# A change to a kernel

A Trainium2 kernel in raw Bass. Each change is traced through the code before it is run; then its result is given, and at the end why.

## The inputs

From the reference program:

~~~python
D_MODEL = 1024
BATCH = 1
SEQ = 512
DEPTH = 2
MIX_WIDTH = D_MODEL
HEAD_DIM = 64
N_HEADS_DIFF = MIX_WIDTH // (4 * HEAD_DIM)
N_HEADS_FOX = MIX_WIDTH // (2 * HEAD_DIM)
DIFF_WIDTH = N_HEADS_DIFF * 2 * HEAD_DIM
FOX_WIDTH = N_HEADS_FOX * HEAD_DIM
IN_WIDTH = 3 * DIFF_WIDTH + 3 * FOX_WIDTH + N_HEADS_FOX
ROT_DIM = HEAD_DIM // 4
ROPE_THETA = 500000.0
Q_BLOCK = 128
D_FF = ((8 * D_MODEL // 3 + 255) // 256) * 256
EPS = 1e-6
NEG_INF = -1e30
DEPTH_2 = 1
SB_HEADS = 8
SB_HEAD_DIM = 64
SB_WIDTH = SB_HEADS * SB_HEAD_DIM
HG_HEADS = 4
HG_KEY_DIM = 128
HG_VAL_DIM = 128
HG_KEY_WIDTH = HG_HEADS * HG_KEY_DIM
HG_WIDTH = HG_HEADS * HG_VAL_DIM
HG_CHUNK = 64
MIX_WIDTH_2 = SB_WIDTH + HG_WIDTH
FFN_HIDDEN = -(-8 * D_MODEL // (3 * 256)) * 256
IN_SIZES = (SB_WIDTH, SB_WIDTH, SB_WIDTH, HG_KEY_WIDTH, HG_KEY_WIDTH,
            HG_WIDTH, HG_WIDTH, D_MODEL, D_MODEL)
IN_WIDTH_2 = sum(IN_SIZES)
_drawn_inputs = setup_inputs
def setup_inputs(seed=0):
    out = dict(first_inputs(seed))
    for name, value in second_inputs(seed + 1).items():
        if name != "x":
            out[name + "_2"] = value
    return out
def setup_inputs(seed=0):
    import zlib
    import numpy as np
    out = dict(_drawn_inputs(seed))
    spreads = {}
    factors = {'norm1_g_2': 8.0,
     'q_norm_g_2': 26.425,
     'k_norm_g_2': 27.515,
     'lb_table_2': 8.0,
     'hg_norm_g_2': 8.0,
     'norm2_g_2': 7.617}
    for name, (base, spread) in spreads.items():
        noise = np.random.default_rng([zlib.crc32(name.encode()), seed]).standard_normal(out[name].shape)
        drawn = base * np.exp(spread * noise) if base else spread * noise
        out[name] = __import__('jax').numpy.asarray(drawn.astype(out[name].dtype))
    for name, factor in factors.items():
        out[name] = (out[name] * factor).astype(out[name].dtype)
    return out
~~~

## The kernel

This version passes the check below. Parts that the changes do not touch are left out, as marked.

~~~python
import math
from contextlib import ExitStack
import numpy as np
import concourse.bass as bass
from concourse import mybir
F32 = mybir.dt.float32
F32R = mybir.dt.float32r
BF16 = mybir.dt.bfloat16
I32 = mybir.dt.int32
ALU = mybir.AluOpType
ACT = mybir.ActivationFunctionType
AX = mybir.AxisListType
P = 128
SEQ = 512
D = 1024
DEPTH = 2
T = SEQ // P
KD = D // P
CW = 512
F = 2816
KF = F // P
HD = 64
NEG = -1.0e30
EPS = 1e-6
ROT = 8
THETA = 500000.0
LAM_INIT = [0.8 - 0.6 * math.exp(-0.3 * l) for l in range(DEPTH)]
R = 4
LO_PIECES = 4
VECTOR_ROWS = [8, 8, 8, 8, 8, 4, 4, 1, 1, 1]
# ... lines 31 to 37 stand in the diff
TWO_PI = []
_rest = 2 * math.pi
for _bits in (6, 6, 6):
    _e = math.floor(math.log2(_rest)) - _bits + 1
    _part = math.floor(_rest / 2.0 ** _e) * 2.0 ** _e
    TWO_PI.append(_part)
# ... lines 44 to 47 left out
def shape_constants():
    s = np.arange(P)[:, None]
    t = np.arange(P)[None, :]
    sums = [s <= t]
    pairs = [s == t]
    for level in range(LEVELS):
# ... lines 54 to 56 left out
        sums.append(same & np.where(right, s <= t, s > t))
        pairs.append(right & (((s >> level) & 1) == 0) & ((s >> (level + 1)) == (t >> (level + 1))))
    sums += [s > t, s < t, s >= 0 * t]
    return {
        "identity": np.eye(P, dtype=np.float32),
        "causal": np.where(t > s, np.float32(NEG), np.float32(0)),
        "sums": np.stack(sums, 1).astype(np.float32),
# ... lines 64 to 70 left out
CLASSIC = 2
# ... lines 72 to 76 left out
HALF = SEQ // 2
# ... lines 78 to 90 left out
SET0 = {}
_a, _b = 0, 0
for _name, _n in STAGES:
    SET0[_name] = (_a, _b)
# ... lines 95 to 127 left out
def build(nc, x, positions, attn_pre_g, w_in, forget_bias, lam_q1, lam_k1, lam_q2, lam_k2, diff_sub_g,
# ... lines 129 to 132 left out
    with ctx:
        def sb(name, shape, dt=F32, scope=ctx):
            return scope.enter_context(nc.sbuf_tensor(name, shape, dt))
        def sem(name):
            return ctx.enter_context(nc.semaphore(name))
# ... lines 138 to 146 left out
        ident = sb("ident", [P, P])
# ... lines 148 to 167 left out
        mixc = sb("mixc", [P, 8])
# ... lines 169 to 195 left out
        R2 = sb("R2", [P, 28672])
        def at1(a, *dims):
            return view(R1, a, dims)
        def at2(a, *dims):
            return view(R2, a, dims)
# ... lines 201 to 213 left out
        for n, name in enumerate(("S2", "S1", "S4")):
            s_hi[name], s_lo[name] = view(UR, 2048 * n, (4, HALF)), view(UR, 2048 * n + 1024, (4, HALF))
        s_f = {name: view(UF, 3072 + 2048 * n + 1024, (4, HALF)) for n, name in enumerate(("S2", "S1", "S4"))}
# ... lines 217 to 223 left out
        LO_SLOT = {LO_A: (0, B11), LO_C: (2, t_24), LO_B: (1, t_3), LO_D: (3, B21), LO_E: (4, B22), LO_A2: (0, t_1), LO_B2: (1, t_24)}
# ... lines 225 to 232 left out
        KA = at2(2048, T, CW)
        MIX = XN
        VA = at2(4096, T, CW)
        QB = at2(6160, T, CW)
        KB = at2(8208, T, CW)
# ... lines 238 to 244 stand in the diff
        rot = at2(16560, 4, T, ROT * 8)
        QBT = at1(0, 4, SEQ)
        KBT = at1(2048, 4, SEQ)
        decay = at2(18608, T, P)
        decay_r = at2r(18608, T, P)
# ... lines 250 to 284 left out
        lam_in = at2(13600, DEPTH * 4, HD)
        lam_s = at2(14112, 8)
        lam_t = at2(14120, DEPTH * 2, HD)
        PS = ctx.enter_context(nc.psum_tensor("PS", [P, 8, 512], F32))
        x_in = [sem(f"x_in{t}") for t in range(T)]
        const_in = sem("const_in")
        gain_in = sem("gain_in")
        raw_in = [sem(f"raw_in{r}") for r in range(R)]
        up_in = [sem(f"up_in{r}") for r in range(R)]
        hi_ready, lo_ready, w_used = sem("hi_ready"), sem("lo_ready"), sem("w_used")
        evac = [sem("evac0"), sem("evac1")]
        xn_ready, ts_mm, ts_hi, ts_lo = sem("xn_ready"), sem("ts_mm"), sem("ts_hi"), sem("ts_lo")
        x_ready, sq_done, ss_ready, y0_ready = sem("x_ready"), sem("sq_done"), sem("ss_ready"), sem("y0_ready")
        yg_done, tile_done, half_sq, base_ready = (
            sem(n) for n in ("yg_done", "tile_done", "half_sq", "base_ready"))
        silu_done, h_mul, h_hi, h_lo = sem("silu_done"), sem("h_mul"), sem("h_hi"), sem("h_lo")
        unit_in = [sem("unit_in0"), sem("unit_in1")]
        xf_made, s_made, s_hi_done, s_lo_done = sem("xf_made"), sem("s_made"), sem("s_hi_done"), sem("s_lo_done")
        t_made, u_hi, u_lo, u_used = sem("t_made"), sem("u_hi"), sem("u_lo"), sem("u_used")
        p1_copied, u2_copied, p7_out, c22_done, c21_done, sg1_done, sg2_done = (
            sem(n) for n in ("p1_copied", "u2_copied", "p7_out", "c22_done", "c21_done", "sg1_done", "sg2_done"))
        trig_done, lam_dots, lam_exps = sem("trig_done"), sem("lam_dots"), sem("lam_exps")
        fw_done, first_in, gain_mm, gain_done = sem("fw_done"), sem("first_in"), sem("gain_mm"), sem("gain_done")
        rows_in, rows_mm, rows_done = sem("rows_in"), sem("rows_mm"), sem("rows_done")
        dve_step, act_step, pool_step = sem("dve_step"), sem("act_step"), sem("pool_step")
# ... lines 310 to 315 stand in the diff
        out_done = sem("out_done")
        lb_max, lb_exp = sem("lb_max"), sem("lb_exp")
        sig_done, qk_copied, qk_sq, log_done, f_sum, key_done = (sem(n) for n in ("sig_done", "qk_copied", "qk_sq", "log_done", "f_sum", "key_done"))
        oh_sq, hg_rstd = sem("oh_sq"), sem("hg_rstd")
        z_mm, l_done, sp_done, rest_mm, arg_done, w_exp, w_mask, av_mm, av_ev = (
            sem(n) for n in ("z_mm", "l_done", "sp_done", "rest_mm", "arg_done", "w_exp", "w_mask", "av_mm", "av_ev"))
        e_mm, e_exp, after_mm, after_exp, qe_done, ke_done, a_mm, a_sum, ket_mm, ket_ev, kv_mm, state_done, oh_mm, oh_ev = (
            sem(n) for n in ("e_mm", "e_exp", "after_mm", "after_exp", "qe_done", "ke_done", "a_mm", "a_sum", "ket_mm",
                             "ket_ev", "kv_mm", "state_done", "oh_mm", "oh_ev"))
        in2_tile, in2_ev, lf_mm, lf_act, lf_dve, gate_sig = (
            sem(n) for n in ("in2_tile", "in2_ev", "lf_mm", "lf_act", "lf_dve", "gate_sig"))
        gate_tile = sem("gate_tile")
        a_read, joined, diff_sq, diff_rstd = sem("a_read"), sem("joined"), sem("diff_sq"), sem("diff_rstd")
        y_sb_done, final_ready = sem("y_sb_done"), sem("final_ready")
# ... lines 330 to 361 left out
        TILED = ["out0", "down0", "out1", "down1", "out2", "down2"]
        def wait_tile(engine, stage, t):
            if t < T - 1:
                engine.wait_ge(tile_done, (T - 1) * TILED.index(stage) + t + 1)
            else:
                engine.wait_ge(w_used, 4 * (LAP0[stage] + LAPS[stage]))
# ... lines 368 to 380 stand in the diff
            items2 += [(QS[:, :, cols], P, [q[:, h, :] for q in QST], one_head[:, :]), (KS[:, :, cols], P, KST[:, h, :], qkg[:, 1:2])]
        units1 = [("diff", (h, m), i) for h in range(4) for i in range(T) for m in range(2)]
        units1 += [("fox", (2 * pair + m, m), i) for pair in range(4) for i in range(T) for m in range(2)]
        has_output = [not (kind == "diff" and m == 0) for kind, (h, m), i in units1]
        def outputs(u):
            return sum(has_output[:u + 1])
        def joins(u):
            return sum(1 for kind, (h, m), i in units1[:u + 1] if kind == "diff" and m == 1)
# ... lines 389 to 409 left out
        def _(sp):
# ... lines 411 to 413 left out
            def load_lap(stage, lap, chunk, lap3, slots=range(R)):
                row = P * sum(sum(lap_subs(stage, before)) for before in range(lap3))
                for r, subs in enumerate(lap_subs(stage, lap3)):
                    rows = slice(row, row + subs * P)
# ... lines 418 to 423 left out
                    elif stage == "branch2":
# ... lines 425 to 444 left out
            def load_units(stage):
                gate, up = weights[stage]
                for n in range(UNITS):
                    g = UNITS * FFN_AT[stage] + n
                    cols = slice((CLASSIC + n) * HALF, (CLASSIC + n + 1) * HALF)
                    for half in range(2):
# ... lines 451 to 455 left out
                        rows = slice(half * 4 * P, half * 4 * P + 4 * P)
                        for m, w in enumerate((gate, up)):
                            sp.dma_start(raw_k[:, 4 * half:4 * half + 4, m * HALF:(m + 1) * HALF],
                                         w[rows, cols].rearrange("(k p) n -> p k n", p=P)).then_inc(unit_in[half], 16)
# ... lines 460 to 468 left out
            for v, rows in zip(vectors, VECTOR_ROWS):
                sp.dma_start(const_rows[row:row + rows, :], v.rearrange("(k p) -> k p", p=P)).then_inc(rows_in, 16)
                row += rows
            for v in (q_norm_g_2[0], k_norm_g_2[0]):
                for n in range(2):
                    sp.dma_start(const_rows[row:row + 1, HD * n:HD * n + HD], v.unsqueeze(0)).then_inc(rows_in, 16)
# ... lines 475 to 486 left out
            for dst, src in loads:
                sp.dma_start(dst, src, allow_slow_non_contiguous=True).then_inc(const_in, 16)
# ... lines 489 to 515 left out
        def _(pool):
            def lo_slot(lap, r):
                pool.wait_ge(hi_ready, 4 * lap + r + 1)
                for n in range(LO_PIECES):
                    cols = slice(n % 2 * (CW // 2), n % 2 * (CW // 2) + CW // 2)
# ... lines 521 to 602 left out
        def _(act):
# ... lines 604 to 622 left out
            def transposed_hi(stage, late=R, ks=range(KD)):
                ts = TS_OF[stage]
                for k in ks:
# ... lines 626 to 628 left out
                    nc.scalar.activation(xt_hi[:, k, :], PS[:, turn_bank(stage) + k % 4, :], ACT.Copy,
                                         scale=gcol[:, ts, k:k + 1]).then_inc(ts_hi, 1)
            def half_hi(stage, half, ks):
                ts = TS_OF[stage]
                for k in ks:
                    act.wait_ge(ts_mm, TS0[stage] + KD * half + (k | 1) + 1)
                    nc.scalar.activation(xt_hi[:, k, 256 * half:256 * half + 256],
                                         PS[:, half_bank(stage, half, k), k % 2 * 256:k % 2 * 256 + 256], ACT.Copy,
                                         scale=gcol[:, ts, k:k + 1]).then_inc(ts_hi, 1)
            def first_root(n, count):
                link(nc.scalar.activation(small[:, 3, 0:n], small[:, 0, 0:n], ACT.Ln, scale=1.0 / count, bias=EPS))
                roots[0] += 1
                nc.scalar.activation(small[:, 1, 0:n], small[:, 3, 0:n], ACT.Exp, scale=-0.5).then_inc(y0_ready, 1)
            def norm_tile(n, t):
# ... lines 643 to 650 left out
                nc.scalar.activation(small[:, 1, t:t + 1], small[:, 3, t:t + 1], ACT.Exp, scale=-0.5).then_inc(y0_ready, 1)
                roots[0] += 1
            def post_tile(stage, n_post, t, junk):
                first = first_set(stage)
                wait_tile(act, stage, t)
                if t == 0:
                    act.wait_ge(evac[first], SET0[stage][first] + 1)
# ... lines 658 to 664 left out
                nc.scalar.activation(small[:, 1, t:t + 1], small[:, 3, t:t + 1], ACT.Exp, scale=-0.5).then_inc(y0_ready, 1)
# ... lines 666 to 682 left out
            for dst, src in ((ident[:, :], identity), (gain_rows, attn_pre_g[0].rearrange("(k p) -> k p", p=P))):
                act.dma_start(dst, src, allow_slow_non_contiguous=True).then_inc(first_in, 16)
# ... lines 685 to 699 left out
            nc.scalar.activation(lam_s[:, 4:8], lam_s[:, 0:4], ACT.Exp).then_inc(lam_exps, 1)
            act.wait_ge(lb_max, 1)
            nc.scalar.activation(lbc[:, 0:2, :], lbc[:, 0:2, :], ACT.Exp).then_inc(lb_exp, 1)
# ... lines 703 to 705 left out
            def turned_out(item, bank):
                src, rows, dst, scale = item
                if not isinstance(dst, list):
                    return nc.scalar.activation(dst, PS[0:rows, bank, :], ACT.Copy, scale=scale)
                for m in range(2):
                    last = nc.scalar.activation(dst[m], PS[:, bank, :], ACT.Copy, scale=scale[:, m:m + 1])
                return last
            def attention1(l):
# ... lines 714 to 720 left out
                link(nc.scalar.activation(fy[:, 1], fy[:, 1], ACT.Exp, scale=-1.0))
                nc.scalar.activation(fy[:, 1], fy[:, 1], ACT.Ln, bias=1.0).then_inc(f_log, 1)
                hi_first(f"out{l}")
                for n, item in enumerate(items1):
                    if n % 2 == 0:
                        act.wait_ge(tr_mm, len(items1) * l + n + 1)
                        turned_out(item, 2 + n % 6).then_inc(tr_act, 1)
                b, bo, bj = len(units1) * l, n_out * l, n_join * l
                for u in range(len(units1) + TURN):
                    v = u - TURN
                    if v >= 0 and has_output[v]:
                        i = units1[v][2]
                        n = outputs(v)
                        act.wait_ge(pt_mm, bo + n)
                        if bo + n > 2:
# ... lines 736 to 741 stand in the diff
                        if u >= PROBS and has_output[u - PROBS]:
                            act.wait_ge(pt_mm, bo + outputs(u - PROBS))
                        elif u >= PROBS:
                            act.wait_ge(joined, bj + joins(u - PROBS + 1))
                        elif l and u == 0:
                            act.wait_ge(pt_mm, bo)
                        if u == COLUMNS_AT:
# ... lines 749 to 755 stand in the diff
                        first_root(16, 2 * HD)
            def product_with_post(stage, n_post, next_stage, junk):
                laps, first = LAPS[stage] // 2, first_set(stage)
                for lap in range(1, laps + 1):
                    hi_lap(stage, LAP0[stage] + lap, lap % laps)
# ... lines 761 to 764 left out
                last.then_inc(evac[first], 1)
# ... lines 766 to 771 left out
            def swiglu(stage, next_stage):
# ... lines 773 to 780 left out
                def unit_hi(n, which):
                    g = UNITS * f + n
                    slot, src = LO_SLOT[which]
# ... lines 784 to 789 left out
                    elif PRODUCTS * g + LO_AFTER[which] > 0:
                        act.wait_ge(u_used, PRODUCTS * g + LO_AFTER[which])
                    nc.scalar.activation(slot_hi[slot], src, ACT.Copy).then_inc(u_hi, 1)
# ... lines 793 to 866 left out
            def turn_side(n):
                if n % 2 == 0:
                    act.wait_ge(tr_mm, 2 * len(items1) + n + 1)
                    turned_out(items2[n], 4 + n % 4).then_inc(tr_act, 1)
                yield
            def sb_side(u):
                v = u - 3
                if 0 <= v < len(units2):
# ... lines 875 to 877 left out
                    nc.scalar.activation(buf, buf, ACT.Exp).then_inc(w_exp, 1)
# ... lines 879 to 910 left out
            def hg_side(u):
# ... lines 912 to 917 left out
                if u < len(hg_units):
# ... lines 919 to 921 left out
                    nc.scalar.activation(hg_e[u % 2][:, 0:LEVELS + 1, :], psum_e, ACT.Exp).then_inc(e_exp, 1)
                yield
                if u < n_states:
                    act.wait_ge(after_mm, u + 1)
                    nc.scalar.activation(hg_e[u % 2][:, LEVELS + 1, :], PS[:, 4, 0:P], ACT.Exp).then_inc(after_exp, 1)
                if 0 <= w < len(hg_units) and hg_units[w][1] == 3:
                    act.wait_ge(oh_sq, w + 1)
                    cols = slice(w - 3, w + 1)
                    link(nc.scalar.activation(small[:, 3, cols], small[:, 0, cols], ACT.Ln, scale=1.0 / P, bias=EPS))
                    nc.scalar.activation(small[:, 1, cols], small[:, 3, cols], ACT.Exp, scale=-0.5).then_inc(y0_ready, 1)
# ... lines 932 to 997 left out
        def _(dve):
# ... lines 999 to 1087 left out
            for m in range(2):
                rows = slice(HD * m, HD * m + HD)
# ... lines 1090 to 1107 left out
            V.tensor_reduce(lam_s[:, 0:4], lam_t, AX.X, ALU.add).then_inc(lam_dots, 1)
# ... lines 1109 to 1119 left out
            link(V.tensor_scalar(lbc[:, 5, :], lbc[:, 4, :], -1.0, 1.0, ALU.mult, ALU.add))
            def rotary(buf):
# ... lines 1122 to 1130 left out
                link(V.tensor_tensor(t2, r[2], r[3], ALU.add))
            def attention1(l):
                stage = f"in{l}"
                dst = (QA, KA, VA, QB, KB, None)
                for c in range(6):
                    if c == 5:
                        dve.wait_ge(f_turned, l + 1)
                        parts = PS[:, 1, 0:T * 16].rearrange("p (t h) -> p t h", h=16)
                        link(V.tensor_tensor(fy[:, 0], parts[:, :, 0:8], fbias[:, l, :].unsqueeze(1).to_broadcast([P, T, 8]), ALU.add))
                        V.tensor_tensor(fy[:, 0], parts[:, :, 8:16], fy[:, 0], ALU.add).then_inc(f_biased, 1)
# ... lines 1141 to 1143 left out
                    src = banks(c % 2)
                    if c == 5:
                        V.tensor_copy(VB[:, :, :, 0:HD], heads(src, 8)).then_inc(evac[1], 1)
                    elif c >= 2:
                        V.tensor_copy(dst[c], src).then_inc(evac[c % 2], 1)
                        if c == 2:
                            V.memset(VB[:, :, :, HD:HD + 1], 1.0)
                            V.memset(decay, 0.0)
                            for n in range(4):
                                own = ident[:, :].rearrange("p (m r) -> p m r", m=2)[:, :, 2 * n:2 * n + 2]
                                ins = V.tensor_reduce(rsum[:, n:n + 1], own, AX.XY, ALU.add)
                            link(ins)
                            for n in range(4):
                                ins = V.tensor_scalar(pair_rows[:, n, :], SUMS[:, ONES, :], rsum[:, n:n + 1], None, ALU.mult)
                            ins.then_inc(pair_rows_done, 1)
                    else:
                        link(V.tensor_copy(dst[c], src))
                        V.memset(mark[:, c:c + 1], 1.0).then_inc(evac[c % 2], 1)
# ... lines 1162 to 1173 stand in the diff
                link(ins)
                for m in range(2):
# ... lines 1176 to 1181 stand in the diff
                    if v >= 0 and has_output[v]:
                        kind, (h, m), i = units1[v]
                        n = outputs(v)
                        o = PS[:, 6 + n % 2, :]
                        dve.wait_ge(o_mm, bo + n)
                        if kind == "fox":
                            r = rsum[:, v % 4:v % 4 + 1]
                            link(V.reciprocal(r, o[:, HD:HD + 1]))
                            V.tensor_scalar(MIX[:, i, CW + h * HD:CW + (h + 1) * HD], o[:, 0:HD], r, None,
# ... lines 1191 to 1198 left out
                                        negate=True).then_inc(max_done, 2)
                    v = u - JOIN
                    if 0 <= v < len(units1) and units1[v][0] == "diff" and has_output[v]:
                        n, pair = P * (units1[v][2] + 1), (v // 2) % 8
                        dve.wait_ge(exp_done, b + v + 1)
# ... lines 1204 to 1211 stand in the diff
                            dve.wait_ge(diff_sq, l + 1)
                        ins = V.tensor_reduce(small[:, 0, 4 * t:4 * t + 4], SQ[:, t, :].rearrange("p (h d) -> p h d", h=4),
                                              AX.X, ALU.add)
                        if t == T - 1:
                            ins.then_inc(ss_ready, 1)
                            dve.wait_ge(ss_ready, l + 1)
                            link(V.tensor_scalar(small[:, 2, 0:16], small[:, 0, 0:16], 1.0 / (2 * HD), EPS, ALU.mult, ALU.add))
                    if u == DIFF_ROOT + 1:
                        refine(slice(0, 16)).then_inc(diff_rstd, 1)
            def product_with_post(stage, n_post, yg, next_stage):
                first = first_set(stage)
                gain = G[:, :].rearrange("p (k n) -> p k n", n=P)
                def tile(t):
                    dve.wait_ge(half_sq, 4 * n_post + t + 1)
                    V.scalar_tensor_tensor(small[:, 2, t:t + 1], ssq[:, 1, t:t + 1], 1.0 / D, vbase[:, t:t + 1],
                                           ALU.mult, ALU.add)
# ... lines 1228 to 1230 left out
                    else:
                        ins.then_inc(evac[1 - first], 1)
                        dve.wait_ge(evac[1 - first], SET0[stage][1 - first] + 1)
                    link(refine(slice(t, t + 1)))
                    x = X[:, t, :].rearrange("p (k n) -> p k n", n=P)
                    V.scalar_tensor_tensor(x, yg[:, t], small[:, 5, t:t + 1], x, ALU.mult, ALU.add).then_inc(x_ready, 1)
# ... lines 1237 to 1240 left out
                dve.wait_ge(evac[first], SET0[stage][first] + 1)
                V.tensor_scalar(vbase[:, :], ssq[:, 0, :], 1.0 / D, EPS, ALU.mult, ALU.add).then_inc(base_ready, 1)
                dve.wait_ge(base_ready, n_post + 1)
                norm_follows(next_stage, tile)
            def swiglu(stage):
# ... lines 1246 to 1255 left out
                def tokens(ks):
                    V.tensor_tensor(XF[:, ks, :], xt_hi[:, ks, :].bitcast(F32), xt_lo[:, ks, :].bitcast(F32),
                                    ALU.add).then_inc(xf_made, 1)
# ... lines 1259 to 1263 left out
                def unit_lo(n, which):
                    slot, src = LO_SLOT[which]
                    dve.wait_ge(u_hi, PRODUCTS * (UNITS * f + n) + which)
                    V.tensor_tensor(slot_lo[slot], src, slot_hi[slot].bitcast(F32), ALU.subtract).then_inc(u_lo, 1)
# ... lines 1268 to 1324 left out
                for n in range(UNITS):
# ... lines 1326 to 1340 left out
                    V.tensor_tensor(c22_s, rc, p7_s, ALU.add).then_inc(c22_done, 1)
# ... lines 1342 to 1346 left out
                    V.tensor_tensor(c21_s, rb, p7_s, ALU.add).then_inc(c21_done, 1)
# ... lines 1348 to 1361 left out
            for c in range(2):
# ... lines 1363 to 1365 left out
                V.memset(mark[:, c:c + 1], 1.0).then_inc(evac[c], 1)
                V.memset(mark[:, 2:3], 1.0).then_inc(qk_copied, 1)
                dve.wait_ge(qk_sq, c + 1)
                V.tensor_reduce(small[:, 0, 0:32].rearrange("p (t h) -> p t h", h=8), heads(SQ2, 8), AX.X,
                                ALU.add).then_inc(ss_ready, 1)
# ... lines 1371 to 1378 left out
            def turn_side(n):
                src, rows, to, scale = items2[n]
                if n % 2:
                    dve.wait_ge(tr_mm, 2 * len(items1) + n + 1)
                    V.tensor_scalar(to, PS[:, 4 + n % 4, :], scale, None, ALU.mult).then_inc(tr_dve, 1)
                yield
            def sb_side(u):
# ... lines 1386 to 1394 left out
                if v >= 0 and units2[v][1] == 0:
                    h = units2[v][0]
                    dve.wait_ge(av_mm, v + 1)
                    V.tensor_copy(MIX[:, :, h * HD:(h + 1) * HD],
                                  PS[:, 7, 0:T * HD].rearrange("p (t d) -> p t d", d=HD)).then_inc(av_ev, 1)
# ... lines 1400 to 1415 left out
            def forget_side():
# ... lines 1417 to 1419 left out
                V.tensor_scalar(KHT, logf_t, -1.0, 1.0, ALU.mult, ALU.add).then_inc(key_done, 1)
# ... lines 1421 to 1436 left out
            def hg_norm(i):
                cols = slice(4 * i, 4 * i + 4)
                dve.wait_ge(oh_sq, 4 * i + 4)
                link(V.tensor_scalar(small[:, 2, cols], small[:, 0, cols], 1.0 / P, EPS, ALU.mult, ALU.add))
                refine(cols).then_inc(hg_rstd, 1)
            def hg_side(u):
# ... lines 1443 to 1445 left out
                if 0 <= w < len(hg_units):
                    i, h = hg_units[w]
                    cols = slice(h * P, (h + 1) * P)
# ... lines 1449 to 1507 left out
            for q in range(3):
                cols = slice((q // 2) * CW, (q // 2 + 1) * CW)
# ... lines 1510 to 1536 left out
            def out2_tile(t):
                wait_tile(dve, "out2", t)
                V.tensor_tensor(X[:, t, CW:D], X[:, t, CW:D], PS[:, t, :], ALU.add).then_inc(x_ready, 1)
# ... lines 1540 to 1542 left out
            V.tensor_tensor(X[:, :, 0:CW], X[:, :, 0:CW], banks(0), ALU.add).then_inc(final_ready, 1)
            for t in range(T):
                wait_tile(dve, "down2", t)
                V.tensor_tensor(X[:, t, CW:D], X[:, t, CW:D], PS[:, 4 + t, :], ALU.add).then_inc(final_ready, 1)
        @block.tensor
        def _(pe):
# ... lines 1549 to 1558 left out
            def transposed_start(stage):
                s = turn_bank(stage) // 4
                if SET0[stage][s]:
                    pe.wait_ge(evac[s], SET0[stage][s])
# ... lines 1563 to 1574 left out
            def set_free(stage, c, s):
                n = SET0[stage][s] + c // 2 if isinstance(c, int) else SET0[stage][s] + c
                if not (isinstance(n, int) and n == 0):
                    pe.wait_ge(evac[s], n)
# ... lines 1579 to 1596 left out
            def chunk_by_half(stage, s):
                for half in range(2):
                    for r in range(R):
                        if half == 0:
                            pe.wait_ge(lo_ready, 4 * LAP0[stage] + r + 1)
                        for sub in range(2):
                            k = 2 * r + sub
                            if half == 0 and k == KD - 1:
                                turn_half(stage, 1, range(4))
                                if stage == "in0":
                                    pe.wait_ge(rows_in, 16 * (len(VECTOR_ROWS) + 4))
                                    nc.tensor.transpose(PS[:, ROWS_BANK, 0:CONST_ROWS], const_rows[0:CONST_ROWS, :],
                                                        ident[0:CONST_ROWS, 0:CONST_ROWS]).then_inc(rows_mm, 1)
# ... lines 1610 to 1614 left out
                            if is_ffn(stage):
                                tok = slice(256 * half, 256 * half + 256)
                                for j in range(4):
                                    cols = slice(j * P, (j + 1) * P)
# ... lines 1619 to 1676 left out
            def forget_logits(l):
                pe.wait_ge(evac[0], SET0[f"in{l}"][0] + 3)
# ... lines 1679 to 1689 left out
            def project(stage):
# ... lines 1691 to 1698 left out
                for c in range(2, n):
                    pe.wait_ge(evac[c % 2], SET0[stage][c % 2] + c // 2)
# ... lines 1701 to 1714 left out
            def swiglu(stage):
                f = FFN_AT[stage]
                seen = KF // 2 * f
                pe.wait_ge(evac[1], SET0[stage][1])
                chunk_by_half(stage, 1)
                pe.wait_ge(evac[0], SET0[stage][0])
                for r in range(R):
                    pe.wait_ge(lo_ready, 4 * (LAP0[stage] + 1) + r + 1)
                    for sub in range(2):
                        k = 2 * r + sub
                        for j in range(4):
                            cols = slice(j * P, (j + 1) * P)
# ... lines 1727 to 1734 left out
                def product(bank, slot, tok, fresh):
                    for k in range(4):
                        for j in range(2):
                            cols = slice(j * P, (j + 1) * P)
                            last = three(bank[:, j * HALF:(j + 1) * HALF], slot_hi[slot][:, k, cols], slot_lo[slot][:, k, cols],
# ... lines 1740 to 1770 left out
            def transpose_item(n, base, items, bank, reuse):
                src, rows, _, _ = items[n]
                m = n - reuse
                if m >= 0:
                    done = base // 2 + m // 2 + 1
                    pe.wait_ge(tr_dve if m % 2 else tr_act, done)
                for t in range(T):
                    last = nc.tensor.transpose(PS[0:rows, bank, t * P:(t + 1) * P], src[:, t, :], ident[:, :])
# ... lines 1779 to 1797 stand in the diff
                    if 0 <= v < len(units1) and has_output[v]:
                        i = units1[v][2]
                        n = outputs(v)
                        if units1[v][0] == "diff":
                            pe.wait_ge(joined, bj + joins(v))
                        else:
                            pe.wait_ge(exp_done, b + v + 1)
                        if bo + n > 2:
# ... lines 1806 to 1812 stand in the diff
                        upto = P * (i + 1)
                        pair, q, kk = (h, QAT, KAT) if kind == "diff" else (h // 2, QBT, KBT)
                        halves = slice(0, HD), slice(HD, P)
                        if b + u >= 4:
# ... lines 1817 to 1824 stand in the diff
                        if kind == "fox":
                            for m in range(2):
                                mm(PS[:, u % 4 + m, 0:upto], pair_rows[halves[m], pair, :], decayT[halves[m], 0:upto],
                                   start=False, stop=False)
# ... lines 1829 to 1836 stand in the diff
                    v = u - PRODUCT
                    if v >= 0 and has_output[v]:
                        kind, (h, m), i = units1[v]
                        n = outputs(v)
                        pe.wait_ge(pt_ev, bo + n)
                        if bo + n > 2:
# ... lines 1843 to 1848 stand in the diff
                                      start=j == 0, stop=j == i)
                        last.then_inc(o_mm, 1)
            pe.wait_ge(first_in, 32)
            nc.tensor.transpose(PS[:, 0, 0:KD], gain_rows, ident[0:KD, 0:KD]).then_inc(gain_mm, 1)
            pe.wait_ge(gain_done, 1)
            turn_half("in0", 0, range(4))
# ... lines 1855 to 1868 left out
            def in2_products(c, r):
# ... lines 1870 to 1873 left out
                for sub, t in tiles:
# ... lines 1875 to 1877 left out
                    elif k == 0 and t == 0:
                        pe.wait_ge(evac[0], SET0["in2"][0] + 1)
# ... lines 1880 to 1888 left out
                    elif k == KD - 1:
                        last.then_inc(in2_tile, 1)
                    yield
            def turn_steps(n):
                pe.wait_ge(evac[1], SET0["branch2"][1])
# ... lines 1894 to 1896 left out
            def sb_steps(u):
                if u == 0:
                    pe.wait_ge(tr_act, len(items1) + len(items2) // 2)
                    pe.wait_ge(tr_dve, len(items1) + len(items2) // 2)
# ... lines 1901 to 1959 left out
            def hg_steps(u):
# ... lines 1961 to 2006 left out
                if 0 <= v < n_states:
                    if v >= 1:
                        pe.wait_ge(state_done, v)
                    nc.tensor.transpose(PS[:, 7, 256:256 + P], hg_k[v % 2][:, LEVELS, :], ident[:, :]).then_inc(ket_mm, 1)
# ... lines 2011 to 2084 left out
        args.append(nc.dram_tensor(name, a.shape, mybir.dt.from_np(a.dtype), kind="ExternalInput").ap())
# ... lines 2086 to 2089 left out
~~~

## The check

Each version is built for the chip and then run in the instruction-level simulator with its race detector on. The run must end, and the outputs must be finite and agree with the reference within bounds. A version can fail by a data race, a semaphore race, a deadlock, NaN or inf, wrong values, a read of memory that it has not written, or a refusal by the build. The simulator fills memory that was never written with NaN and refuses most reads of bytes that still belong to an earlier tile. The race detector takes semaphore waits and drains, with what follows from them, as order. Queue order serves between TensorE's matmuls and transposes, except in the row-tile case below; on another engine it does not order a compute instruction's write after an earlier compute instruction's read, whatever the distance. It also counts as data races, when nothing orders them, two engines on one PSUM bank and 32-partition quadrant, reads included; two matmuls from different row tiles of one tiling mode into one bank and quadrant; and two Pool instructions in which different Q7 cores both read or both write the same 16 partitions, the cores being counted from each operand's start partition. A wait on an engine's compute instruction covers its earlier compute instructions. Most reads of SBUF or PSUM bytes last written under another tensor's name are refused, padding included.

## Change 1, to the kernel above

~~~diff
--- before.py
+++ after.py
@@ -31,7 +31,8 @@
 CONST_ROWS = sum(VECTOR_ROWS) + 2
 ROWS_BANK = 5
 JOIN, TURN, PRODUCT, OUTPUT = 2, 5, 7, 8
-COLUMNS_AT, SUMS_BANK, COLUMNS_BANK = 2, 6, 7
+COLUMNS_AT, SUMS_BANK, COLUMNS_BANK = 7, 1, 6
+SUMS_AT = 256
 PROBS = TURN + 1
 LEVELS = 7
 EXP_TABLE = "natural_log_exp_and_others"
@@ -238,7 +239,7 @@
         VB = at2(10384, T, 8, 65)
         QAT = at2(12464, 4, SEQ)
         KAT = at2(14512, 4, SEQ)
-        prob = at2(6160, PROBS, SEQ)
+        prob = [at2(a, 1, SEQ)[:, 0, :] for a in (16560, 17072, 19120, 19632, 23216, 23728)]
         probT = at2(20144, 2, SEQ)
         f_rows = at2(21168, 1, SEQ)[0:16, 0, :]
         SQ = at2(21168, T, CW)
@@ -310,6 +311,7 @@
         qk2_done = sem("qk2_done")
         f_mm, f_copied, f_turned, f_biased, f_log, f_gate, c_mm, c_placed = (sem(n) for n in ("f_mm", "f_copied", "f_turned", "f_biased", "f_log", "f_gate", "c_mm", "c_placed"))
         c_turned, c_copied, pair_rows_done = sem("c_turned"), sem("c_copied"), sem("pair_rows_done")
+        fox_mm, fox_ev = sem("fox_mm"), sem("fox_ev")
         tr_mm, tr_act, tr_dve = sem("tr_mm"), sem("tr_act"), sem("tr_dve")
         s_mm, max_done, exp_done, pt_mm, pt_ev, o_mm, o_norm = (
             sem(n) for n in ("s_mm", "max_done", "exp_done", "pt_mm", "pt_ev", "o_mm", "o_norm"))
@@ -368,13 +370,13 @@
         DIFF_SUMS, DIFF_ROOT = 43, 49
         def lap_subs(stage, lap3):
             return DOWN_SUBS[4 * lap3:4 * lap3 + 4] if is_down(stage) else [2] * 4
-        items1 = []
+        items1, items_fox = [], []
         for h in range(4):
             cols = slice(h * P, (h + 1) * P)
             items1 += [(QA[:, :, cols], P, QAT[:, h, :], HD ** -0.5), (KA[:, :, cols], P, KAT[:, h, :], 1.0)]
         for h in range(4):
             cols = slice(h * P, (h + 1) * P)
-            items1 += [(QB[:, :, cols], P, QBT[:, h, :], HD ** -0.5), (KB[:, :, cols], P, KBT[:, h, :], 1.0)]
+            items_fox += [(QB[:, :, cols], P, QBT[:, h, :], HD ** -0.5), (KB[:, :, cols], P, KBT[:, h, :], 1.0)]
         items2 = []
         for h in range(4):
             cols = slice(h * P, (h + 1) * P)
@@ -736,6 +738,9 @@
                             act.wait_ge(o_mm, bo + n - 2)
                         nc.scalar.activation(probT[:, n % 2, 0:P * (i + 1)], PS[:, 4 + n % 2, 0:P * (i + 1)],
                                              ACT.Copy).then_inc(pt_ev, 1)
+                    if u < len(items_fox):
+                        act.wait_ge(fox_mm, len(items_fox) * l + u + 1)
+                        turned_out(items_fox[u], 6 + u % 2).then_inc(fox_ev, 1)
                     if u < len(units1):
                         kind, (h, m), i = units1[u]
                         act.wait_ge(max_done, b + u + 1)
@@ -749,7 +754,7 @@
                             act.wait_ge(c_turned, l + 1)
                             nc.scalar.activation(decayT, PS[:, COLUMNS_BANK, :], ACT.Copy).then_inc(c_copied, 1)
                         sums_to = dict(accum_out=dsum[:, (u // 2) % 8, m:m + 1]) if kind == "diff" else {}
-                        nc.scalar.activation(prob[:, u % PROBS, 0:P * (i + 1)], PS[:, u % 4, 0:P * (i + 1)], ACT.Exp,
+                        nc.scalar.activation(prob[u % PROBS][:, 0:P * (i + 1)], PS[:, u % 4, 0:P * (i + 1)], ACT.Exp,
                                              bias=nmax[:, u % 4:u % 4 + 1], **sums_to).then_inc(exp_done, 1)
                     if u == DIFF_ROOT:
                         act.wait_ge(ss_ready, l + 1)
@@ -1162,12 +1167,8 @@
                         if l == 0 and c == 0:
                             dve.wait_ge(trig_done, 1)
                         rotary(dst[c])
-                for n, (src, rows, to, scale) in enumerate(items1):
-                    if n % 2:
-                        dve.wait_ge(tr_mm, len(items1) * l + n + 1)
-                        V.tensor_scalar(to, PS[0:rows, 2 + n % 6, :], scale, None, ALU.mult).then_inc(tr_dve, 1)
                 dve.wait_ge(c_mm, l + 1)
-                c_sum = PS[:, SUMS_BANK, 0:T * 8].rearrange("p (t a m) -> p t a m", a=4, m=2)
+                c_sum = PS[:, SUMS_BANK, SUMS_AT:SUMS_AT + T * 8].rearrange("p (t a m) -> p t a m", a=4, m=2)
                 parts = [decay_r[:, :, HD * m:HD * m + 8].rearrange("p t (a b) -> p t a b", b=2) for m in range(2)]
                 for m in range(2):
                     ins = V.tensor_scalar(parts[m][:, :, :, 0], c_sum[:, :, :, m], -1.0, None, ALU.mult)
@@ -1176,6 +1177,10 @@
                     ins = V.scalar_tensor_tensor(parts[m][:, :, :, 1], c_sum[:, :, :, m], -1.0,
                                                  parts[m][:, :, :, 0].bitcast(F32), ALU.mult, ALU.subtract)
                 ins.then_inc(c_placed, 1)
+                for n, (src, rows, to, scale) in enumerate(items1):
+                    if n % 2:
+                        dve.wait_ge(tr_mm, len(items1) * l + n + 1)
+                        V.tensor_scalar(to, PS[0:rows, 2 + n % 6, :], scale, None, ALU.mult).then_inc(tr_dve, 1)
                 b, bo = len(units1) * l, n_out * l
                 for u in range(len(units1) + OUTPUT):
                     v = u - OUTPUT
@@ -1204,8 +1209,8 @@
                         link(V.reciprocal(drec[:, pair, :], dsum[:, pair, :]))
                         link(V.scalar_tensor_tensor(mixc[:, pair:pair + 1], drec[:, pair, 1:2], dsum[:, pair, 0:1],
                                                     lam[:, l:l + 1], ALU.mult, ALU.mult))
-                        V.scalar_tensor_tensor(prob[:, v % PROBS, 0:n], prob[:, v % PROBS, 0:n], mixc[:, pair:pair + 1],
-                                               prob[:, (v - 1) % PROBS, 0:n], ALU.mult, ALU.add).then_inc(joined, 1)
+                        V.scalar_tensor_tensor(prob[v % PROBS][:, 0:n], prob[v % PROBS][:, 0:n], mixc[:, pair:pair + 1],
+                                               prob[(v - 1) % PROBS][:, 0:n], ALU.mult, ALU.add).then_inc(joined, 1)
                     if 0 <= u - DIFF_SUMS < T:
                         t = u - DIFF_SUMS
                         if t == 0:
@@ -1779,19 +1784,19 @@
                 last.then_inc(tr_mm, 1)
             def attention1(l):
                 stage = f"in{l}"
-                pe.wait_ge(evac[1], SET0[stage][1] + 3)
                 base = len(items1) * l
-                for n in range(len(items1)):
-                    transpose_item(n, base, items1, 2 + n % 6, 6)
-                pe.wait_ge(tr_act, (base + len(items1)) // 2)
-                pe.wait_ge(tr_dve, (base + len(items1)) // 2)
+                transpose_item(0, base, items1, 2, 6)
+                transpose_item(1, base, items1, 3, 6)
                 pe.wait_ge(f_gate, l + 1)
-                sums = PS[:, SUMS_BANK, :]
+                sums = PS[:, SUMS_BANK, SUMS_AT:CW]
                 mm(sums[:, 0:8 * T], SUMS[:, UPTO, :], fy[:, 2, :, :], start=True, stop=False)
                 for back in range(1, T):
                     last = mm(sums[:, 8 * back:8 * T], SUMS[:, ONES, :], fy[:, 2, 0:T - back, :],
                               start=False, stop=back == T - 1)
                 last.then_inc(c_mm, 1)
+                pe.wait_ge(evac[1], SET0[stage][1] + 3)
+                for n in range(2, len(items1)):
+                    transpose_item(n, base, items1, 2 + n % 6, 6)
                 b, bo, bj = len(units1) * l, n_out * l, n_join * l
                 for u in range(len(units1) + PRODUCT):
                     v = u - TURN
@@ -1806,7 +1811,7 @@
                             pe.wait_ge(pt_ev, bo + n - 2)
                         for j in range(i + 1):
                             last = nc.tensor.transpose(PS[:, 4 + n % 2, j * P:(j + 1) * P],
-                                                       prob[:, v % PROBS, j * P:(j + 1) * P], ident[:, :])
+                                                       prob[v % PROBS][:, j * P:(j + 1) * P], ident[:, :])
                         last.then_inc(pt_mm, 1)
                     if u < len(units1) and u % 2 == 0:
                         kind, (h, _), i = units1[u]
@@ -1817,8 +1822,16 @@
                             pe.wait_ge(exp_done, b + u - 2)
                         if u == 0:
                             pe.wait_ge(pair_rows_done, l + 1)
+                            pe.wait_ge(c_placed, l + 1)
+                        if kind == "diff" and i == 0:
+                            pe.wait_ge(tr_act, base // 2 + h + 1)
+                            pe.wait_ge(tr_dve, base // 2 + h + 1)
+                        if u == 2:
+                            pe.wait_ge(tr_act, base // 2 + 4)
+                            pe.wait_ge(tr_dve, base // 2 + 4)
                         if kind == "fox":
                             pe.wait_ge(c_copied, l + 1)
+                            pe.wait_ge(fox_ev, len(items_fox) * (l + 1))
                         for m in range(2):
                             mm(PS[:, u % 4 + m, 0:upto], q[halves[m], pair, upto - P:upto], kk[halves[m], pair, 0:upto],
                                start=True, stop=False)
@@ -1829,8 +1842,19 @@
                         for m in range(2):
                             mm(PS[:, u % 4 + m, upto - P:upto], ident_b[:, :], causal_b[:, :], start=False,
                                stop=True).then_inc(s_mm, 1)
+                    if u < len(items_fox):
+                        if u >= 2:
+                            pe.wait_ge(fox_ev, len(items_fox) * l + u - 1)
+                        elif u == 0:
+                            pe.wait_ge(tr_act, base // 2 + 3)
+                        else:
+                            pe.wait_ge(tr_dve, base // 2 + 3)
+                        for t in range(T):
+                            last = nc.tensor.transpose(PS[:, 6 + u % 2, t * P:(t + 1) * P], items_fox[u][0][:, t, :], ident[:, :])
+                        last.then_inc(fox_mm, 1)
                     if u == COLUMNS_AT:
                         pe.wait_ge(c_placed, l + 1)
+                        pe.wait_ge(fox_ev, len(items_fox) * (l + 1) - 1)
                         for t in range(T):
                             last = nc.tensor.transpose(PS[:, COLUMNS_BANK, t * P:(t + 1) * P], decay[:, t, :], ident[:, :])
                         last.then_inc(c_turned, 1)
@@ -1843,6 +1867,7 @@
                             pe.wait_ge(o_norm, bo + n - 2)
                         if n <= 2:
                             pe.wait_ge(c_copied, l + 1)
+                            pe.wait_ge(fox_ev, len(items_fox) * (l + 1))
                         for j in range(i + 1):
                             vals, width = (VA[:, j, h * P:(h + 1) * P], P) if kind == "diff" else (VB[:, j, h, :], HD + 1)
                             last = mm(PS[:, 6 + n % 2, 0:width], probT[:, n % 2, j * P:(j + 1) * P], vals,
~~~

### Trace

1. Hunks in order.
- Constants: `COLUMNS_AT` 2→7, `SUMS_BANK` 6→1, `COLUMNS_BANK` 7→6, new `SUMS_AT = 256`.
- `prob`: one block at 6160 becomes six rows of R2, at 16560, 17072, 19120, 19632, 23216, 23728.
- Semaphores `fox_mm`, `fox_ev` are new.
- `items1` shrinks from 16 to 8 entries; `items_fox` takes the 8 Q/K turns of the fox heads.
- ACT: fox evacuation from bank 6+u%2; exp writes `prob[u % PROBS]`.
- DVE: c_sum read from bank 1 at column 256; its odd-item loop moves after `c_placed`; the join uses the list.
- PE: items 0 and 1 and the sums go before the `evac[1]` wait; the blanket tr waits become waits at u; fox turns enter the loop; more waits before columns and products.

2. Ranges in R2. `prob[0:2]` cover 16560–17584, exactly `rot` (4·4·64 = 1024). `prob[2:4]` cover 19120–20144, between the end of `decay` (18608+512) and `probT` at 20144. `prob[4:6]` cover 23216–24240, starting where `SQ` ends (21168+2048). All end below 28672. Lines 250–284, which may place other views there, are left out; no printed view collides except `rot`.

3. Does exp race with `rot`? Rotary runs on DVE at c=0,1. ACT writes `prob[0]` after `act.wait_ge(max_done, b + u + 1)`, a later DVE increment, so that write is ordered. In layer 1, rotary rewrites `rot` over layer 0's probabilities. DVE has by then passed `dve.wait_ge(o_mm, bo + n)` for the last output; PE had waited `exp_done` or `joined` and issued its prob transposes before those products. Reads and writes are covered.

4. Early items 0 and 1 go to banks 2 and 3 before `evac[1]`+3. Are those banks and QA, KA ready? `forget_logits` opens with `pe.wait_ge(evac[0], SET0[f"in{l}"][0] + 3)`, the evacuation of c=4 from set 0. On DVE that follows rotary of c=0 and c=1, which ends in a link. So QA and KA are final and banks 2, 3 are read out. The rest of forget_logits is left out; the printed reader of its turned result uses bank 1.

5. Sums in bank 1, columns 256–287. Bank 1 earlier held the turned logits in columns 0–63, read by DVE up to `f_biased`. PE waits `f_gate`, and ACT's exp and Ln on fy, ending in `f_log`, come between; the `f_gate` increment itself is left out. The old code read those same logits and the gates derive from them, so the chain is a data dependency. The first mm has start=True, which by the Trainium skill's PSUM page clears bits of the bank, not data; the old logits are dead.

6. Then does the first score write bank 1 while DVE reads c_sum? At u=0 `pe.wait_ge(c_placed, l + 1)` stands before the scores into banks 0, 1, and `c_placed` rides on the last instruction that reads c_sum.

7. Could moving `f_gate` ahead of `evac[1]` form a cycle? DVE raises `f_biased` at the top of c=5, after c=4, before waiting for chunk 5. PE issues chunk 5 in project. ACT does f_log before its item loop. DVE then waits `c_mm` before the odd items; PE needs DVE's odd item only at n=7, after `c_mm`. No cycle in the printed lines.

8. Items, layer 0: n=2,3,4,5 go to banks 4,5,6,7 after `evac[1]`+3; n=6 goes to bank 2 with m=0, waiting tr_act≥1; n=7 to bank 3 waiting tr_dve≥1. Each engine makes 4 increments a layer. Layer 1 has base=8, base//2=4: n=6 waits tr_act≥5. The second block uses `2 * len(items1)` = 16 for tr_mm and `len(items1) + ...` = 8 for tr_act; two layers give 16 and 8. Consistent.

9. Removed blanket waits on tr_act, tr_dve. Scores at u=0 need QAT and KAT of head 0: `base // 2 + h + 1` = 1 of each, items 0 and 1. At u=8, h=1 needs 2. Scores at u=2 write banks 2, 3, last holding items 6 and 7; the u==2 waits demand 4 of both. Prob transposes start at u=6 (v=1, n=1, bank 5), after that wait, so items 2 and 3 have left banks 4, 5.

10. Fox turns. u=0 bank 6: held item 4, third ACT item, wait tr_act≥3. u=1 bank 7: item 5, third DVE item, tr_dve≥3. u=2: fox_ev≥1, item 0. u=7: fox_ev≥6, item 5, bank 7. Layer 1: u=2 waits 9. All match the bank holder. QB and KB were evacuated before `evac[1]`+3 and no longer lie under prob (6160–10256 is free of it).

11. Is the QBT/KBT write into R1 safe against earlier R1 contents? ACT writes after `fox_mm`, which PE issues after the projection's own products, so PE's reads there are ended. PE reads them first at u=32 after `fox_ev, len(items_fox) * (l + 1)`. ACT Copy with scale from PSUM to SBUF is the form the even items already had.

12. Columns at u=7 in bank 6: fox 6 was its last holder, and `fox_ev ≥ 8l+7` covers it. ACT at u=7 evacuates fox 7, then waits `c_turned`, then copies decayT. Does PE at u=7 wait on something behind itself? It needs ACT's fox copy in iteration 6; that follows pt_ev for v=1, whose transposes PE issued at its own u=6. ACT's exp of 5 needs max_done 6, and the scores for 4 and 5 are issued at PE u=4, needing exp_done≥2. The chain runs backwards only.

13. First products: u=8, v=1, n=1, bank 7: `c_copied` and `fox_ev` of all 8. ACT reaches c_copied in iteration 7 after max_done 8, from scores issued at PE u=6, and pt_mm≥1. n=2 in bank 6 has the same waits. For the six-row ring, ACT at u=6 waits joined≥1 and at u=7 pt_mm≥1, as PROBS=6 requires. The last trip, `v` = last unit, uses the same counters.

14. The join reads `prob[v % PROBS]` and `prob[(v - 1) % PROBS]` over 0:n, both written by exp with the same i, so no unwritten bytes are read. Both start at partition 0.

15. Weighing: no printed fault. The riskiest new access is the moved prob rows, closed against `rot` by the `max_done` and `o_mm` waits; the rows at 19120 and 23216 depend partly on views left out. Next is bank 1 shared by the sums and scores, closed by `pe.wait_ge(c_placed, l + 1)` at u=0. The forecast is a pass.

Verdict before the run: it passes the check (chance of passing: 82 in 100).

### Result

The version passed the check. It also gave the right result on a Trainium2 chip.

## Why change 1 passed

A near version failed with a data race:

~~~text
RaceCondition: Single-core race (core 0)
WRITE(R2) without proper synchronization with prior op READ(R2) which is PE instruction #699, but this WRITE is only synchronized with PE instructions through #698.
Prior Instruction I-9761 :  PE Matmult wait:S[fox_ev]>=4 out=[dt.float32@PS_set+3584:[[4096, 128], [1, 128]]] in=[dt.float32@ident_set:[[128, 128], [1, 128]], dt.float32@R2_set+8464:[[28672, 128], [1, 128]]] start_tensor_calc=True stop_tensor_calc=True is_transpose=True tile_size=(128, 128) tile_position=(0, 0) 
[cut]
~~~

From that version to this one:

~~~diff
--- before.py
+++ after.py
@@ -240,5 +240,5 @@
         QAT = at2(12464, 4, SEQ)
         KAT = at2(14512, 4, SEQ)
-        prob = at2(6160, PROBS, SEQ)
+        prob = [at2(a, 1, SEQ)[:, 0, :] for a in (16560, 17072, 19120, 19632, 23216, 23728)]
         probT = at2(20144, 2, SEQ)
         f_rows = at2(21168, 1, SEQ)[0:16, 0, :]
@@ -755,5 +755,5 @@
                             nc.scalar.activation(decayT, PS[:, COLUMNS_BANK, :], ACT.Copy).then_inc(c_copied, 1)
                         sums_to = dict(accum_out=dsum[:, (u // 2) % 8, m:m + 1]) if kind == "diff" else {}
-                        nc.scalar.activation(prob[:, u % PROBS, 0:P * (i + 1)], PS[:, u % 4, 0:P * (i + 1)], ACT.Exp,
+                        nc.scalar.activation(prob[u % PROBS][:, 0:P * (i + 1)], PS[:, u % 4, 0:P * (i + 1)], ACT.Exp,
                                              bias=nmax[:, u % 4:u % 4 + 1], **sums_to).then_inc(exp_done, 1)
                     if u == DIFF_ROOT:
@@ -1210,6 +1210,6 @@
                         link(V.scalar_tensor_tensor(mixc[:, pair:pair + 1], drec[:, pair, 1:2], dsum[:, pair, 0:1],
                                                     lam[:, l:l + 1], ALU.mult, ALU.mult))
-                        V.scalar_tensor_tensor(prob[:, v % PROBS, 0:n], prob[:, v % PROBS, 0:n], mixc[:, pair:pair + 1],
-                                               prob[:, (v - 1) % PROBS, 0:n], ALU.mult, ALU.add).then_inc(joined, 1)
+                        V.scalar_tensor_tensor(prob[v % PROBS][:, 0:n], prob[v % PROBS][:, 0:n], mixc[:, pair:pair + 1],
+                                               prob[(v - 1) % PROBS][:, 0:n], ALU.mult, ALU.add).then_inc(joined, 1)
                     if 0 <= u - DIFF_SUMS < T:
                         t = u - DIFF_SUMS
@@ -1812,5 +1812,5 @@
                         for j in range(i + 1):
                             last = nc.tensor.transpose(PS[:, 4 + n % 2, j * P:(j + 1) * P],
-                                                       prob[:, v % PROBS, j * P:(j + 1) * P], ident[:, :])
+                                                       prob[v % PROBS][:, j * P:(j + 1) * P], ident[:, :])
                         last.then_inc(pt_mm, 1)
                     if u < len(units1) and u % 2 == 0:
~~~

The fox turns now run inside the score loop, so they read `QB` and `KB` while ACT is already writing `prob`. The line that keeps this right is the new `prob = [at2(a, 1, SEQ)[:, 0, :] for a in (16560, ...)]`.

The near version kept `prob = at2(6160, PROBS, SEQ)`, which is 6160–9232 in R2: all of `QB` (6160–8208) and half of `KB` (8208–10256). Its message names a PE transpose reading R2+8464 into PS+3584 with `fox_ev`>=4. That is bank 7, u=5, layer 0: `items_fox[5]`, the `KB` columns 256–383, t=0.

The write is ACT's exp of unit 4: the repair moves only `prob`, row 4 alone lies over that read, the join writes odd rows only, and the next exp into row 4, unit 10, comes after ACT has waited for all eight fox items. Row 4 starts at 8208 and i=2 makes it 384 wide, so it reaches 8592, over the transpose's 8464–8592. ACT at u=4 has waited only `fox_mm` for item 4, which fits the message's bound: synchronised through #698, with the read at #699.

The kernel before the change also had `prob` over `QB` and `KB`. There PE turned all 16 items and waited `tr_act` and `tr_dve` before the first score, which every exp follows through `max_done`. The deciding rule, that the write needs synchronisation with the earlier read, comes from the check and the message.

The trace in hindsight. Step 10 decided it, in half a sentence: "no longer lie under prob (6160–10256 is free of it)". It did not say that the old place would have raced with the fox turns; step 15 instead named `rot` as the pair to fear for the moved rows.

One false step, 7: "PE needs DVE's odd item only at n=7". That is the first need; u=0, u=1, u=2 and each later diff unit with i == 0 wait on `tr_dve` again. All of these come after `c_mm`, so the absence of a cycle stands.

Steps 2, 4, 5 and 11 leaned on left-out lines (other R2 views, `forget_logits`, the `f_gate` increment, R1's earlier contents). The pass closes those doubts for the simulator's race detector.

To carry over. When reads are moved from before a loop into it, list every buffer the loop writes at overlapping addresses, and check for each trip that the writer waits for the moved read of that trip and of later ones, or that the ranges no longer overlap.
